# A change to a kernel

A Trainium2 kernel in Tile. Each change is traced through the code before it is run; then its result is given, and at the end why.

## The inputs

From the reference program:

~~~python
D_MODEL = 1024
BATCH = 1
SEQ = 256
DEPTH = 2
GRID_W = 64
CTX_LEN = 256
ROPE_BASE = 10000.0
N_MOD = 6
MLA_HEADS = 8
MLA_Q_RANK = 256
MLA_KV_RANK = 128
MLA_NOPE = 64
MLA_ROPE = 32
MLA_V = 64
MLA_SCALE = (MLA_NOPE + MLA_ROPE) ** -0.5
Q_BLOCK = 128
RET_HEADS = 8
RET_DK = 64
RET_DV = 64
RET_CHUNK = 128
DN_HEADS = 8
DN_DK = 128
DN_DV = 128
DN_CONV = 5
DN_CHUNK = 64
PEER_HEADS = 8
PEER_KEYS = 128
PEER_N = PEER_KEYS * PEER_KEYS
PEER_QDIM = 256
PEER_TOPK = 16
PEER_BLOCK = 128
DEEPNORM_ALPHA = (2 * DEPTH) ** 0.25
DEEPNORM_BETA = (8 * DEPTH) ** -0.25
N_EVEN = (DEPTH + 1) // 2
N_ODD = DEPTH // 2
AR_SIZES = (MLA_Q_RANK, MLA_KV_RANK, MLA_ROPE, RET_HEADS * RET_DK, RET_HEADS * RET_DK, RET_HEADS * RET_DV, RET_HEADS * RET_DV)
AR_IN = MLA_Q_RANK + MLA_KV_RANK + MLA_ROPE + 2 * RET_HEADS * RET_DK + 2 * RET_HEADS * RET_DV
AR_OUT = MLA_HEADS * MLA_V + RET_HEADS * RET_DV
DN_IN = 2 * DN_HEADS * DN_DK + 2 * DN_HEADS * DN_DV + 4 * DN_HEADS
~~~

The reference program's inputs, by name, type and shape:

~~~text
x: float32 [1, 256, 1024]
c: float32 [1, 1024]
ctx: float32 [1, 256, 1024]
c_ctx: float32 [1024]
ada_w: float32 [2, 1024, 6144]
ada_b: float32 [2, 6144]
ln1_g: float32 [2, 1024]
ln1_b: float32 [2, 1024]
ln2_g: float32 [2, 1024]
ln2_b: float32 [2, 1024]
ar_w_in: float32 [1, 1024, 2464]
mla_q_norm: float32 [1, 256]
mla_w_uq: float32 [1, 256, 768]
mla_kv_norm: float32 [1, 128]
mla_w_ukv: float32 [1, 128, 1024]
ret_gn_g: float32 [1, 512]
ar_w_out: float32 [1, 1024, 1024]
dn_w_in: float32 [1, 1024, 4128]
dn_conv: float32 [1, 5, 3072]
dn_a_log: float32 [1, 2, 8]
dn_dt_bias: float32 [1, 2, 8]
dn_norm_g: float32 [1, 128]
dn_w_out: float32 [1, 1024, 1024]
peer_w_q: float32 [2, 1024, 2048]
peer_k1: float32 [2, 8, 128, 128]
peer_k2: float32 [2, 8, 128, 128]
peer_u: float32 [2, 16384, 1024]
peer_v: float32 [2, 16384, 1024]
~~~

## The kernel

This version passes the check below. Parts that the changes do not touch are left out, as marked.

~~~python
# ... lines 1 to 6 stand in the diff
from concourse import mybir
F32 = mybir.dt.float32
F32R = mybir.dt.float32r
F16 = mybir.dt.float16
I32 = mybir.dt.int32
U32 = mybir.dt.uint32
AF = mybir.ActivationFunctionType
ALU = mybir.AluOpType
AX = mybir.AxisListType
PSUM = bass.MemoryType.PSUM
DRAM = bass.MemoryType.DRAM
P = 128
D = 1024
KD = D // P
T = 256
NTB = T // P
T2 = 2 * T
ALPHA = math.sqrt(2.0)
MLA_SCALE = 96.0 ** -0.5
NH = 8
NE = 128
TOPK = 16
OH = 16
WG = 32
# ... lines 31 to 36 stand in the diff
def _consts():
    c = {}
    c["ident"] = np.eye(P, dtype=np.float32)
    def rope(dim):
        n = dim // 4
        inv = 10000.0 ** (-np.arange(n, dtype=np.float64) / n)
        row = np.repeat(np.arange(T // 64), 64).astype(np.float64)
        col = np.tile(np.arange(64), T // 64).astype(np.float64)
        ang = np.concatenate([row[:, None] * inv, col[:, None] * inv], axis=-1)
        return np.cos(ang).T, np.sin(ang).T
    cos, sin = rope(32)
    cosf = np.concatenate([cos, cos])
    sinf = np.concatenate([-sin, sin])
    qt = np.zeros((P, 2 * T))
    qt[:64] = 1.0
    qt[64:96, :T] = 1.0
    qt[64:96, T:] = cosf
    qt[96:, T:] = sinf
    c["ropeq"] = qt.astype(np.float32)
    kt = np.zeros((P, 2 * T))
    kt[64:, :T] = 1.0
    kt[0:32, T:] = kt[32:64, T:] = sinf
    kt[64:96, T:] = kt[96:, T:] = cosf
    c["ropek"] = kt.astype(np.float32)
    cos, sin = rope(64)
    c["rcos"] = np.tile(np.concatenate([cos, cos]), (2, 1)).astype(np.float32)
    c["rsin"] = np.tile(np.concatenate([-sin, sin]), (2, 1)).astype(np.float32)
    perm = np.zeros((P, P), np.float32)
    for m in range(P):
        perm[(m // 64) * 64 + (m % 64 + 32) % 64, m] = 1.0
    c["perm"] = perm
    lg = np.log1p(-np.exp2(-5.0 - np.arange(NH)))[:, None, None]
    t = np.arange(T, dtype=np.float64)
    dself = np.exp(np.abs(t[None, :] - t[:, None])[None] * lg) * 0.125
    dctx = (np.exp((T + t[None, :] - t[:, None])[None] * lg) + np.exp((T - t[None, :] + t[:, None])[None] * lg)) * 0.125
    def lay(d):
        return np.ascontiguousarray(d.reshape(NH, NTB, P, T).transpose(0, 2, 1, 3)).astype(np.float32)
    c["dself"], c["dctx"] = lay(dself), lay(dctx)
    blk = np.zeros((P, P), np.float32)
    blk[:64, :64] = blk[64:, 64:] = 1.0 / 64
    c["blk"] = blk
    half = np.zeros((P, 2), np.float32)
    half[:64, 0] = half[64:, 1] = 1.0
    c["half"] = half
    i = np.arange(P)
    c["gt"] = (i[:, None] > i[None, :]).astype(np.float32)
    c["le"] = (i[:, None] <= i[None, :]).astype(np.float32)
    c["lt"] = (i[:, None] < i[None, :]).astype(np.float32)
    c["ge"] = (i[:, None] >= i[None, :]).astype(np.float32)
    q = i // 32
    c["own"] = (q[:, None] == np.arange(4)[None, :]).astype(np.float32)
    c["par"] = (q[:, None] % 2 == np.arange(2)[None, :]).astype(np.float32)
    c["nxt"] = np.stack([(q[:, None] + s == np.arange(4)[None, :]) & (q[:, None] % 2 == (1 - s) // 2) for s in (1, -1)], 1).astype(np.float32)
    return c
SMALL = {"ident": [P], "gt": [P], "le": [P], "lt": [P], "ge": [P], "own": [4], "par": [2], "nxt": [2, 4], "half": [2],
         "ada_c": [2, 6, KD], "ln_c": [2, 2, 2, KD], "q_norm": [2], "kv_norm": [1], "gn_g": [4],
         "dn_conv": [24, 5], "dn_al": [16], "dn_dt": [16], "dn_ng": [1]}
def _kmaj(w):
    k, n = w.shape
    return np.ascontiguousarray(w.reshape(k // P, P, n).transpose(1, 0, 2))
def _chunks(w):
    k, n = w.shape
    return np.ascontiguousarray(w.reshape(k // P, P, n // P, P).transpose(2, 1, 0, 3))
def _bcast(v):
    return np.ascontiguousarray(np.broadcast_to(v[None, :], (P, v.shape[0])))
def _cols(v):
    return np.ascontiguousarray(v.reshape(-1, P).T)
def layout(i):
    i = {k: np.asarray(v) for k, v in i.items()}
    a = {}
    x = np.concatenate([i["ctx"][0], i["x"][0]])
    a["x"] = np.ascontiguousarray(x.reshape(4, P, D).transpose(1, 0, 2))
    a["xT"] = _kmaj(np.ascontiguousarray(x.T))
    a["cc"] = np.ascontiguousarray(np.stack([_cols(i["c_ctx"]), _cols(i["c"][0])], -1))
    a["c_row"] = np.ascontiguousarray(np.broadcast_to(np.stack([i["c_ctx"], i["c"][0]]), (P, 2, D)))
    a["ada_w"] = np.ascontiguousarray(i["ada_w"][0, :, :2 * D].reshape(KD, P, 4, 512).transpose(2, 1, 0, 3))
    a["ada_t"] = np.ascontiguousarray(i["ada_w"].transpose(0, 2, 1).reshape(2, 6, KD, P, D))
    a["ada_c"] = np.ascontiguousarray(i["ada_b"].reshape(2, 6, KD, P).transpose(3, 0, 1, 2))
    for n in ("ln1_g", "ln1_b", "ln2_g", "ln2_b"):
        a[n] = np.stack([_bcast(i[n][l]) for l in range(2)])
    a["ln_c"] = np.ascontiguousarray(np.stack([np.stack([np.stack([_cols(i[f"ln{w}_{z}"][l]) for z in "gb"], 1) for w in (1, 2)], 1) for l in range(2)], 1))
    w = i["ar_w_in"][0]
    kr = w[:, 384:416]
    sw = np.concatenate([kr[:, 16:], kr[:, :16]], 1)
    wt = np.concatenate([w[:, :384], sw, sw, kr, kr, w[:, 416:1440], w[:, 1952:2464]], 1)
    a["ar_in"] = _chunks(wt)
    a["ar_rv"] = _kmaj(w[:, 1440:1952])
    uq = i["mla_w_uq"][0].reshape(256, NH, 96)
    r = uq[:, :, 64:]
    uq = np.concatenate([uq, r[:, :, 16:], r[:, :, :16]], -1)
    a["uq"] = _kmaj(uq.reshape(256, NH * P))
    ukv = i["mla_w_ukv"][0]
    a["uk"] = np.ascontiguousarray(ukv)
    a["uv"] = np.ascontiguousarray(ukv.reshape(P, NH, P)[:, :, 64:].reshape(P, 512))
    a["q_norm"] = _cols(i["mla_q_norm"][0])
    a["kv_norm"] = _cols(i["mla_kv_norm"][0])
    a["gn_g"] = _cols(i["ret_gn_g"][0])
    a["ar_out"] = _kmaj(i["ar_w_out"][0])
    w = i["dn_w_in"][0]
    a["dn_in"] = _chunks(w[:, :4096])
    a["dn_ab"] = _kmaj(w[:, 4096:])
    a["dn_conv"] = np.ascontiguousarray(i["dn_conv"][0].reshape(5, 24, P).transpose(2, 1, 0))
    a["dn_al"] = _bcast(i["dn_a_log"][0].reshape(16))
    a["dn_dt"] = _bcast(i["dn_dt_bias"][0].reshape(16))
    a["dn_ng"] = _cols(i["dn_norm_g"][0])
    a["dn_out"] = _kmaj(i["dn_w_out"][0])
    a["p_wq"] = np.stack([_chunks(i["peer_w_q"][l]) for l in range(2)])
    k12 = np.stack([i["peer_k1"], i["peer_k2"]], 2)
    a["p_k"] = np.ascontiguousarray(k12.transpose(0, 4, 1, 2, 3).reshape(2, P, 16, P))
    a["p_u"] = np.ascontiguousarray(i["peer_u"].reshape(2, NE, P, KD, P).transpose(0, 1, 4, 3, 2))
    a["p_v"] = np.ascontiguousarray(i["peer_v"].reshape(2, NE, P, D))
    a.update(_consts())
    a["small"] = np.concatenate([a.pop(n).reshape(P, -1) for n in SMALL], 1)
    return a
def weave(*gens, until=None, steps=1):
    live = list(gens)
    while live:
        for g in list(live):
            if next(g, live) is live:
# ... lines 156 to 170 stand in the diff
    def tile(self, shape, dtype, tag=None, **kw):
        pool, tag, bufs = self.other.get(tag, (self.pool, tag, kw.pop("bufs", None)))
        return pool.tile(shape, dtype, tag=tag, **{**kw, "bufs": bufs})
class Model:
    def __init__(self, nc, tc, a, dbg=None):
        self.nc, self.tc, self.a = nc, tc, a
        self.dbg = dbg or (lambda *x: None)
        self.n = 0
    def pool(self, es, name, bufs=1, space=None, side="left"):
        kw = {} if space is None else {"space": space}
        return es.enter_context(self.tc.tile_pool(name=name, bufs=bufs, side=side, reuse_waits="tile", **kw))
    def mm(self, out, l, r, start=True, stop=True):
        self.nc.tensor.matmul(out, l, r, start=start, stop=stop)
    def mm3(self, out, ls, rs, start, stop):
        m = self.mm
        m(out, ls[0], rs[0], start, False)
        m(out, ls[0], rs[1], False, False)
        m(out, ls[1], rs[0], False, stop)
    def split(self, pool, x, shape, tag, bufs=None, eng=None, hi_eng="act"):
        nc = self.nc
        self.n += 1
        hi = pool.tile(shape, F32R, tag=tag + "h", name=f"{tag}h{self.n}", bufs=bufs)
        lo = pool.tile(shape, F32R, tag=tag + "l", name=f"{tag}l{self.n}", bufs=bufs)
        if hi_eng == "act":
            nc.scalar.activation(hi, x, AF.Copy)
        else:
            nc.vector.tensor_copy(hi, x)
        (eng or nc.vector).tensor_sub(lo, x, hi.bitcast(F32))
        return hi, lo
    def consts(self, es):
        nc = self.nc
        p = self.const = self.pool(es, "const")
        small = p.tile([P, sum(int(np.prod(s)) for s in SMALL.values())], F32, name="small")
        nc.sync.dma_start(small, self.a["small"])
        self.c, at = {}, 0
        for n, s in SMALL.items():
            v = small[:, at:at + int(np.prod(s))]
            at += int(np.prod(s))
            if len(s) > 1:
                names = [f"d{i}" for i in range(len(s))]
                v = v.rearrange(f"p ({' '.join(names)}) -> p {' '.join(names)}", **dict(zip(names, s)))
            self.c[n] = v
        ones = p.tile([P, P], F32, name="c_ones")
        nc.vector.memset(ones, 1.0)
        self.c["ones"] = ones
        it = p.tile([P, P], F16, name="c_iota")
        nc.gpsimd.iota(it, pattern=[[1, P]], base=0, channel_multiplier=0, allow_small_or_imprecise_dtypes=True)
        self.c["iota"] = it
        for nm, v in (("e5", 1e-5), ("e6", 1e-6)):
            t = p.tile([P, 1], F32, name="c_" + nm)
            nc.vector.memset(t, v)
            self.c[nm] = t
        self.mod = {}
        for l in range(2):
            for m in range(6):
                self.mod[l, m] = p.tile([P, KD, 2], F32, name=f"mod{l}{m}")
    def ada_first(self, pool, ps, xT):
        nc = self.nc
        cc = pool.tile([P, KD, 2], F32, name="cc")
        nc.sync.dma_start(cc, self.a["cc"])
        nc.scalar.activation(cc, cc, AF.Silu)
        for m in range(2):
            rows = pool.tile([2, D], F32, tag="adar", name=f"adar{m}", bufs=1)
            for h in range(2):
                g = 2 * m + h
                o = ps.tile([P, 512], F32, tag="ps", name=f"adap{g}")
                for k0 in range(0, KD, 4):
                    w = pool.tile([P, 4, 512], F32, tag="adaw", name=f"adaw{g}{k0}", bufs=3)
                    nc.sync.dma_start(w, self.a["ada_w"][g, :, k0:k0 + 4, :])
                    for k in range(4):
                        self.mm(o[:2, :], cc[:, k0 + k, :], w[:, k, :], k0 + k == 0, k0 + k == KD - 1)
                nc.scalar.copy(rows[:, h * 512:(h + 1) * 512], o[:2, :])
                nc.scalar.dma_start(xT[:, 2 * g:2 * g + 2, :], self.a["xT"][:, 2 * g:2 * g + 2, :])
            o = ps.tile([P, KD, 2], F32, tag="ps", name=f"adat{m}")
            for k in range(KD):
                self.mm(o[:, k, :], rows[:, k * P:(k + 1) * P], self.c["ident"][:2, :2])
            b = self.c["ada_c"][:, 0, m, :].unsqueeze(2).broadcast_to([P, KD, 2])
            nc.vector.scalar_tensor_tensor(self.mod[0, m], o, float(m), b, ALU.add, ALU.add)
    def silu_rows(self, pool):
        t = pool.tile([P, 2, D], F32, name="c_row")
        self.nc.gpsimd.dma_start(t, self.a["c_row"])
        self.nc.scalar.activation(t, t, AF.Silu)
        self.crow = t
    def ada_unit(self, pool, l, m, k, streams):
        nc = self.nc
        self.n += 1
        w = pool.tile([P, D], F32, tag="adat", name=f"adat{l}{m}{k}", bufs=2)
        nc.sync.dma_start(w, self.a["ada_t"][l, m, k])
        for s in streams:
            j = pool.tile([P, D], F16, tag="adaj", name=f"adaj{l}{m}{k}{s}", bufs=1)
            acc = self.mod[l, m][:, k, s:s + 1]
            nc.vector.tensor_tensor_reduce(j, w, self.crow[:, s, :], op0=ALU.mult, op1=ALU.add, scale=1.0, scalar=self.c["ada_c"][:, l, m, k:k + 1], accum_out=acc)
            if m in (1, 4):
                nc.vector.tensor_scalar_add(acc, acc, 1.0)
    def gate_row(self, pool, ps, l, m, s):
        nc = self.nc
        t = pool.tile([P, D], F32, name=f"gate{l}{m}{s}")
        for h in range(2):
            o = ps.tile([P, 512], F32, tag="ps", name=f"adag{l}{m}{s}{h}")
            for k in range(4):
                self.row_bcast(pool, o[:, k * P:(k + 1) * P], self.mod[l, m][:, h * 4 + k, s:s + 1])
            nc.scalar.copy(t[:, h * 512:(h + 1) * 512], o)
        return t
    def row_bcast(self, pool, out, col):
        self.n += 1
        g = pool.tile([P, P], F32, tag="gcol", name=f"gcol{self.n}", bufs=3)
        self.nc.vector.tensor_scalar_mul(g, self.c["ones"], col)
        self.mm(out, g, self.c["ident"])
    def rstd(self, out, x, scale, eps):
        self.nc.scalar.activation(out, x, AF.Sqrt, bias=self.c[eps][:x.shape[0], :], scale=scale)
        self.nc.vector.reciprocal(out, out)
    def rstd_steps(self, pool, out, x, scale, eps, tag):
        nc, V = self.nc, self.nc.vector
        self.n += 1
        a, y, z = (pool.tile(out.shape, F32, tag=tag + n, name=f"{tag}{n}{self.n}", bufs=2) for n in "ayz")
# ... lines 286 to 293 stand in the diff
    def norm_rows(self, pool, l, which, tag=None):
        rows = []
        for z in "gb":
            t = pool.tile([P, D], F32, name=f"l{z}{l}{which}", **({"tag": tag, "bufs": 2} if tag else {}))
            self.nc.gpsimd.dma_start(t, self.a[f"ln{which}_{z}"][l])
            rows.append(t)
        return rows
    def gates(self, pool, ps, l, which, streams):
        return {s: self.gate_row(pool, ps, l, 2 if which == 1 else 5, s) for s in streams}
    def norm(self, pool, x, ys, gate, z=None):
        nc = self.nc
        self.n += 1
        n = self.n
        t = pool.tile([P, D], F32, tag="lnz", name=f"lnz{n}", bufs=2)
        st = pool.tile([P, 2, 6], F32, tag="lnst", name=f"lnst{n}", bufs=2)
        for h in range(2):
            sl = slice(h * 512, (h + 1) * 512)
            nc.vector.tensor_mul(t[:, sl], ys[h], gate[:, sl])
            if z is None:
                nc.vector.scalar_tensor_tensor(t[:, sl], x[:, sl], ALPHA, t[:, sl], ALU.mult, ALU.add)
            else:
                nc.vector.tensor_add(t[:, sl], t[:, sl], z[:, sl])
            nc.vector.bn_stats(st[:, h, :], t[:, sl])
        mv = pool.tile([P, 2], F32, tag="lnmv", name=f"lnmv{n}", bufs=2)
        nc.vector.bn_aggr(mv, st)
        rs = pool.tile([P, 2], F32, tag="lnrs", name=f"lnrs{n}", bufs=2)
        self.rstd(rs[:, :1], mv[:, 1:2], 1.0, "e5")
        nc.vector.scalar_tensor_tensor(rs[:, 1:], mv[:, 0:1], -1.0, rs[:, :1], ALU.mult, ALU.mult)
        nc.scalar.activation(x, t, AF.Identity, bias=rs[:, 1:], scale=rs[:, :1])
    def affine(self, eng, x, rows):
        eng.tensor_mul(x, x, rows[0])
        eng.tensor_add(x, x, rows[1])
    def modulate(self, pool, ps, l, m, x, s, hs, i0, ln):
        nc = self.nc
        sl = slice(i0 * P, (i0 + 2) * P)
        g, b = (self.c["ln_c"][:, ln[0], ln[1] - 1, z, :] for z in range(2))
        sc = pool.tile([P, KD], F32, tag="msc", name=f"msc{l}{m}{s}", bufs=2)
        sh = pool.tile([P, KD], F32, tag="msh", name=f"msh{l}{m}{s}", bufs=2)
        nc.vector.tensor_mul(sc, self.mod[l, m + 1][:, :, s], g)
        nc.vector.tensor_mul(sh, self.mod[l, m + 1][:, :, s], b)
        nc.vector.tensor_add(sh, sh, self.mod[l, m][:, :, s])
        for k in range(KD):
            self.n += 1
            o = ps.tile([P, 512], F32, tag="ps", name=f"xt{self.n}")
            for i in range(2):
                nc.tensor.transpose(o[:, i * P:(i + 1) * P], x[2 * s + i][:, k * P:(k + 1) * P], self.c["ident"])
            t = pool.tile([P, T], F32, tag="hf", name=f"hf{self.n}", bufs=3)
            nc.vector.tensor_scalar(t, o[:, :T], sc[:, k:k + 1], sh[:, k:k + 1], ALU.mult, ALU.add)
            nc.scalar.copy(hs[0][:, k, sl], t)
            (nc.gpsimd if k % 2 else nc.vector).tensor_sub(hs[1][:, k, sl], t, hs[0][:, k, sl].bitcast(F32))
    def norm_modulate(self, pool, ps, ln, mod, x, streams, ys, gates, hs, zs=None):
        l, m = mod
        def norms(s, y):
            for tb in (2 * s, 2 * s + 1):
                self.norm(pool, x[tb], y[tb], gates[s], zs and zs[tb])
        y = {2 * streams[0] + i: ys(2 * streams[0] + i) for i in range(2)}
        norms(streams[0], y)
        for i, s in enumerate(streams):
# ... lines 352 to 357 left out
    def mixer0(self, open_x, open_h):
        nc, a, c = self.nc, self.a, self.c
        es, eq, eh, ew, ep = (ExitStack() for _ in range(5))
# ... lines 361 to 494 left out
        with ExitStack() as e2:
# ... lines 496 to 502 left out
            weave(low(), pipe([key()] + [ret_proj(j) for j in range(4, 16)], 2), units())
            weave(ret_v())
# ... lines 505 to 625 left out
        rest = pipe([retain(hp) for hp in range(4)], 2)
        weave(pipe([attend(h) for h in range(NH)], 3), until=rest)
        ea.close()
        with ExitStack() as e2:
            p = self.pool(e2, "m0o", 1, side="right")
            w = []
            for k in range(KD):
# ... lines 633 to 635 left out
                next(rest, None)
            weave(rest)
# ... lines 638 to 651 left out
            rows = self.gates(p, ps, 0, 1, (0, 1))
# ... lines 653 to 660 left out
    def route(self, l, hs, parts, ps, first, pd, early):
# ... lines 662 to 666 left out
        V = p.tile([P, nb, NH, 2, TOPK], F32, name=f"V{l}")
        I = p.tile([P, nb, NH, 2, TOPK], U32, name=f"I{l}")
        SC = p.tile([P, nb, NH, TOPK], F32, name=f"SC{l}")
        J = p.tile([P, nb, NH, TOPK], U32, name=f"J{l}")
# ... lines 671 to 718 left out
        def choose(part):
            pr = pipe([project(part, j) for j in range(16)], 2)
            for _ in range(2 * AHEAD):
                next(pr)
                yield
            tp = chain.from_iterable(top(part, j) for j in range(16))
            while True:
# ... lines 726 to 731 left out
        gates, iT, gT = [None] * nb, [None] * nb, [None] * nb
        def decode(part):
            tbs = parts[part]
            n = len(tbs)
            M = n * NH * TOPK
            t0, u = slice(tbs[0], tbs[0] + n), f"{l}{part}"
            g = p.tile([P, n * NH, TOPK], F32, tag="g", bufs=min(2, len(parts)), name="g" + u)
            SCv = SC[:, t0].rearrange("p b h k -> p (b h) k")
            nc.vector.tensor_sub(g, SCv, SCv[:, :, 0:1].broadcast_to([P, n * NH, TOPK]))
            nc.scalar.activation(g, g, AF.Exp)
            gs = p.tile([P, n * NH], F32, tag="gs", bufs=min(2, len(parts)), name="gs" + u)
# ... lines 743 to 745 left out
            nc.vector.tensor_mul(g, g, gs.unsqueeze(2).broadcast_to([P, n * NH, TOPK]))
# ... lines 747 to 763 left out
            If = p.tile([P, n, NH, 2, TOPK], F16, tag="If", bufs=min(2, len(parts)), name="If" + u)
            nc.vector.tensor_copy(If, I[:, t0])
            for i, tb in enumerate(tbs):
                gates[tb] = g[:, i * NH:(i + 1) * NH, :], ra[:, i * P:(i + 1) * P], rb[:, i * P:(i + 1) * P], If[:, i]
        def slots(tb):
            t = f"{l}{tb}"
            g, ra, rb, If = gates[tb]
            tr = ps.tile([P, 512], F32, tag="ps", name="tr" + t)
            for n, r in enumerate((ra, rb)):
# ... lines 773 to 776 left out
                eh = eq.rearrange("p (h k) a -> p h k a", h=NH)
                nc.vector.tensor_tensor(eh, eh, If[:, :, n, :].unsqueeze(2).broadcast_to([P, NH, TOPK, 16]), ALU.mult)
# ... lines 779 to 821 left out
        for part, tbs in enumerate(parts):
            weave(work)
# ... lines 824 to 828 left out
            for _ in range(lead):
# ... lines 830 to 832 left out
            for i, tb in enumerate(tbs):
                if i + 1 < len(tbs):
                    slots(tbs[i + 1])
                weave(spread(tb, *SHARE[part + 1 == len(parts)]), until=work)
        weave(work)
        es.close()
        return wd
    class Dense:
# ... lines 841 to 844 left out
        def early(self, es, ps):
            self.pg = self.m.pool(es, f"gelu{self.l}", 1)
            return chain.from_iterable(self.act(c, ps, "ps") for c in range(self.ring))
# ... lines 848 to 860 left out
        def run(self, wd, done, pool, psa, psv, fill, sums=None, ready=None):
# ... lines 862 to 897 left out
            for c0 in [*range(0, NE - 2 * G, G), NE - 2 * G]:
                group = []
                for c in range(c0, c0 + G if c0 < NE - 2 * G else NE):
                    if c >= done:
                        weave(self.act(c, psa, "act", False))
# ... lines 903 to 918 left out
    def deltanet(self, hs, next_h, open_x, ahead, xt, ps):
# ... lines 920 to 926 left out
        vd = self.dram.tile([4, P, NH, P], F32, name="vd")
        p = self.pool(es, "dn", 1, side=side)
        kT = p.tile([P, NH, T2], F32, name="kT")
        sm = {n: p.tile([P, 4, 16], F32, name=n) for n in ("g", "beta", "negc", "sfx", "tot")}
        ew = ExitStack()
        pv = self.pool(ew, "dnv", 2)
# ... lines 933 to 938 left out
        def gates(pw, pv):
            w = pv.tile([P, KD, 32], F32, tag="wab", name="wab", bufs=1)
            nc.sync.dma_start(w, a["dn_ab"])
            ws = self.split(pv, w, [P, KD, 32], "ab", bufs=1)
            al, dt = c["dn_al"], c["dn_dt"]
            nc.scalar.activation(al, al, AF.Exp)
            nc.vector.tensor_scalar_mul(al, al, -1.0)
            xa, xb, y, t2 = (pw.tile([P, 4, 16], F32, name="sp" + n, bufs=1) for n in "abcd")
            o = ps.tile([P, 512], F32, tag="ps", name="abp")
            for k in range(KD):
                self.mm3(o[:32, :], (ws[0][:, k, :], ws[1][:, k, :]), (hs[0][:, k, :], hs[1][:, k, :]), k == 0, k == KD - 1)
            ab = pw.tile([32, 4, P], F32, name="abT", bufs=1)
            nc.scalar.copy(ab, o[:32, :].rearrange("p (b t) -> p b t", b=4))
            yield
            o = ps.tile([P, 4, 32], F32, tag="ps", name="abt")
            for tb in range(4):
                nc.tensor.transpose(o[:, tb, :], ab[:, tb, :], c["ident"][:32, :32])
            nc.vector.tensor_add(xa, o[:, :, :16], dt.unsqueeze(1).broadcast_to([P, 4, 16]))
            nc.scalar.activation(xb, o[:, :, 16:], AF.Exp, scale=-1.0)
            nc.vector.tensor_scalar_add(xb, xb, 1.0)
            nc.vector.reciprocal(sm["beta"], xb)
            nc.vector.tensor_scalar_mul(t2, xa, -1.0)
            nc.vector.tensor_tensor(y, xa, t2, ALU.min)
            nc.scalar.activation(y, y, AF.Exp)
            nc.vector.tensor_scalar_add(t2, y, 2.0)
            nc.vector.reciprocal(t2, t2)
            nc.vector.tensor_mul(y, y, t2)
            nc.vector.tensor_mul(t2, y, y)
            f = sm["g"]
            nc.vector.memset(f, 2.0 / 17)
            for n in range(15, 0, -2):
                nc.vector.tensor_mul(f, f, t2)
                nc.vector.tensor_scalar_add(f, f, 2.0 / n)
            nc.vector.tensor_mul(f, f, y)
            nc.vector.scalar_tensor_tensor(f, xa, 0.0, f, ALU.max, ALU.add)
            nc.vector.tensor_mul(f, f, al.unsqueeze(1).broadcast_to([P, 4, 16]))
            for _ in range(8):
                yield
            for n, (mf, mb) in (("negc", ("le", "ge")), ("sfx", ("gt", "lt")), ("tot", ("ones", "ones"))):
                o = ps.tile([P, 512], F32, tag="ps", name="ds" + n)
                ov = o[:, :64].rearrange("p (b u) -> p b u", b=4)
                for d, m in enumerate((mf, mb)):
                    self.mm(ov[:, :, d * 8:d * 8 + 8], c[m], sm["g"][:, :, d * 8:d * 8 + 8])
                nc.scalar.activation(sm[n], ov, AF.Exp)
            nc.vector.tensor_scalar_mul(sm["negc"], sm["negc"], -1.0)
        cw = c["dn_conv"]
        def heads(kind, h0, pool, bufs):
            n = f"{kind}{h0}"
            t0 = T if kind in (0, 3) else 0
            ns = 1 if kind in (0, 3) else 2
            N = T2 - t0
            nb = N // P
            if kind < 3:
                cv = pool.tile([P, 2, N], F32, tag="cv", name="cv" + n, bufs=bufs)
            for i in range(2):
                j = kind * 8 + h0 + i
                ws = weights(a["dn_in"][j], f"{j}")
                o = ps.tile([P, 512], F32, tag="ps", name=f"dz{j}")
                step = T if kind == 1 and h0 < 4 else N
                for s in range(0, N, step):
                    sl = slice(t0 + s, t0 + s + step)
                    for k in range(KD):
                        self.mm3(o[:, s:s + step], (ws[0][:, k, :], ws[1][:, k, :]), (hs[0][:, k, sl], hs[1][:, k, sl]), k == 0, k == KD - 1)
                if kind == 3:
                    t = pv.tile([P, N], F32, tag="gt", name=f"gt{j}", bufs=2)
                    nc.scalar.activation(t, o[:, :N], AF.Tanh, scale=0.5)
                    nc.vector.scalar_tensor_tensor(gT[:, h0 + i, :], t, 1.0, o[:, :N], ALU.add, ALU.mult)
                    yield
                    continue
                xp = pv.tile([P, 2, T + 4], F32, tag="xp", name=f"xp{j}")
                nc.vector.memset(xp[:, :, 0:2], 0.0)
                nc.vector.memset(xp[:, :, T + 2:], 0.0)
                nc.scalar.copy(xp[:, :ns, 2:T + 2], o[:, :N].rearrange("p (s t) -> p s t", s=ns))
                co = cv[:, i, :].rearrange("p (s t) -> p s t", s=ns)
                nc.scalar.activation(co, xp[:, :ns, 0:T], AF.Copy, scale=cw[:, j, 0:1])
                for q in range(1, 5):
                    nc.vector.scalar_tensor_tensor(co, xp[:, :ns, q:q + T], cw[:, j, q:q + 1], co, ALU.mult, ALU.add)
                if i == 0:
# ... lines 1017 to 1027 stand in the diff
                    for tb in range(4):
                        nc.tensor.transpose(o[:, tb, :], cv[:, i, tb * P:(tb + 1) * P], c["ident"])
                    nc.scalar.mul(st[:, i], o, 0.5)
                    nc.sync.dma_start(vd[:, :, h0 + i, :].rearrange("b p d -> p b d"), st[:, i])
# ... lines 1032 to 1037 stand in the diff
                    self.mm(o[:, i * nb + tb:i * nb + tb + 1], sq[:, i, tb * P:(tb + 1) * P], c["ones"][:, :1])
            r = pv.tile([P, 2, nb], F32, tag=f"r{nb}", name="dr" + n, bufs=3)
            self.rstd_steps(pv, r, o[:, :2 * nb].rearrange("p (i b) -> p i b", i=2), 1.0, 4e-6, f"r{nb}")
            yield
            for i in range(2):
                h = h0 + i
                o = ps.tile([P, 512], F32, tag="ps", name=f"qb{n}{i}")
                for tb in range(nb):
                    self.row_bcast(pv, o[:, tb * P:(tb + 1) * P], r[:, i, tb:tb + 1])
                if kind == 0:
                    nc.vector.scalar_tensor_tensor(qT[:, h, :], cv[:, i, :], P ** -0.5, o[:, :T], ALU.mult, ALU.mult)
                else:
                    nc.vector.tensor_mul(kT[:, h, :], cv[:, i, :], o)
        def decay(pool, tg, h0, d, n, tag, bufs):
            mr, ml = (("le", "gt"), ("ge", "lt"))[d]
            u = slice(d * 8 + h0, d * 8 + h0 + 4)
            rg = pool.tile([P, 4, P], F32, tag="rg", name="rg" + n, bufs=2)
            nc.gpsimd.tensor_tensor(rg, c[mr].unsqueeze(1).broadcast_to([P, 4, P]), sm["g"][:, tg, u].unsqueeze(2).broadcast_to([P, 4, P]), ALU.mult)
            o = ps.tile([P, 512], F32, tag="ps", name="gd" + n)
            self.mm(o, c[ml], rg.rearrange("p u i -> p (u i)"))
            E = pool.tile([P, 4, P], F32, tag=tag, name="E" + n, bufs=bufs)
            nc.scalar.activation(E, o.rearrange("p (u i) -> p u i", u=4), AF.Exp)
            nc.gpsimd.tensor_mul(E, E, c[mr].unsqueeze(1).broadcast_to([P, 4, P]))
            return E, rg
        class Inverse:
            pass
        def inv_rows(I, h0):
            I.sc1 = self.dram.tile([32, P, 32], F32, name=f"sc1{h0}")
            I.sc2 = self.dram.tile([32, P, 32], F32, name=f"sc2{h0}")
            for tg in range(4):
                tsl = slice(tg * P, (tg + 1) * P)
                es4 = [decay(pi, tg, h0, d, f"{tg}{h0}{d}", "E", 2)[0] for d in range(2)]
                yield
                kk = ps.tile([P, 4, P], F32, tag="ps", name=f"kk{tg}{h0}")
                for i in range(4):
                    self.mm(kk[:, i, :], kT[:, h0 + i, tsl], kT[:, h0 + i, tsl])
                for d in range(2):
                    for i in range(4):
                        ui = d * 8 + h0 + i
                        nc.vector.scalar_tensor_tensor(I.BT[:, tg, d * 4 + i, :], kk[:, i, :], sm["beta"][:, tg, ui:ui + 1], es4[d][:, i, :], ALU.mult, ALU.mult)
                dg = pi.tile([P, 8, 32], F32, tag="dg", name=f"dg{tg}{h0}", bufs=2)
                db = pi.tile([P, 4, 32], F32, tag="db", name=f"db{tg}{h0}", bufs=2)
                for b in range(4):
                    sl = slice(b * 32, b * 32 + 32)
                    nc.scalar.copy(dg[sl, :4], I.BT[sl, tg, :4, sl])
                    nc.scalar.copy(db[sl], I.BT[sl, tg, 4:, sl])
                nc.vector.transpose(dg[:, 4:].rearrange("p u c -> p (u c)"), db.rearrange("p u c -> p (u c)"))
                nc.sync.dma_start(I.sc1[tg * 8:(tg + 1) * 8].rearrange("u p c -> p u c"), dg)
                yield
        def inv_solve(I, h0):
            L = pi.tile([P, 32, 32], F32, tag="sv", name=f"L{h0}", bufs=5)
            nc.sync.dma_start(L.rearrange("p r c -> p (r c)"), I.sc1.rearrange("m (b r) c -> (m b) (r c)", b=4))
            Tt = pi.tile([P, 32, 32], F32, tag="sv", name=f"Tt{h0}", bufs=5)
            nc.gpsimd.memset(Tt, 0.0)
            nc.gpsimd.memset(Tt.rearrange("p r c -> p (r c)")[:, ::33], 1.0)
            tm = pi.tile([P, 32, 32], F32, tag="sv", name=f"tm{h0}", bufs=5)
            for b in range(31):
                n, m = b + 1, 31 - b
                tv = tm.rearrange("p r c -> p (r c)")[:, :n * m].rearrange("p (r c) -> p r c", r=n)
                nc.vector.tensor_tensor(tv, L[:, b:b + 1, b + 1:].broadcast_to([P, n, m]), Tt[:, :n, b:b + 1].broadcast_to([P, n, m]), ALU.mult)
                nc.vector.tensor_sub(Tt[:, :n, b + 1:], Tt[:, :n, b + 1:], tv)
                if b % 3 == 2:
                    yield
            nc.sync.dma_start(I.sc2.rearrange("m (b r) c -> (m b) (r c)", b=4), Tt.rearrange("p r c -> p (r c)"))
            r1 = I.r1 = pi.tile([P, 4, 8, 32], F32, tag="sv", name=f"r1{h0}", bufs=5)
            nc.sync.dma_start(r1.rearrange("p b u c -> p (b u) c"), I.sc2.rearrange("m p c -> p m c"))
            yield
            yield
            r2 = I.r2 = pi.tile([P, 4, 8, 32], F32, tag="sv", name=f"r2{h0}", bufs=5)
            nc.vector.transpose(r2.rearrange("p b u c -> p (b u c)"), r1.rearrange("p b u c -> p (b u c)"))
        def inv_join(I, h0, tg, d):
            TD, TX = ((I.r2, I.r1)[z][:, tg, d * 4:d * 4 + 4, :] for z in (d, 1 - d))
            BT = I.BT[:, tg, d * 4:d * 4 + 4, :]
            u0 = d * 8 + h0
            u = slice(u0, u0 + 4)
            n = f"{h0}{tg}{d}"
            def ji(b, w):
                j, i = slice(b, b + w), slice(b + w, b + 2 * w)
                return (i, j) if d else (j, i)
            def spread(out, x, mask):
                w = mask.shape[1]
                nc.vector.tensor_tensor(out.rearrange("p u (b c) -> p u b c", c=32), x, mask.unsqueeze(1).unsqueeze(3).broadcast_to([P, 4, w, 32]), ALU.mult)
            O = pj.tile([P, 4, P], F32, tag="O", name="O" + n, bufs=4)
            spread(O, BT.rearrange("p u (b c) -> p u b c", c=32), c["nxt"][:, d, :])
            spread(X[:, tg, u, :], TX.unsqueeze(2).broadcast_to([P, 4, 4, 32]), c["own"])
            TC = pj.tile([P, 4, 64], F32, tag="TC", name="TC" + n, bufs=6)
            spread(TC, TD.unsqueeze(2).broadcast_to([P, 4, 2, 32]), c["par"])
            yield
            Y = pj.tile([P, 4, 32], F32, tag="Y", name="Y" + n, bufs=3)
            o = ps.tile([P, 4, 32], F32, tag="ps", name="y" + n)
            for q in range(4):
                self.mm(o[:, q, :], O[:, q, :], TD[:, q, :])
            nc.scalar.copy(Y, o)
            yield
            o = ps.tile([P, 4, P], F32, tag="ps", name="x" + n)
            o2 = ps.tile([P, 4, 32], F32, tag="ps", name="t" + n)
            for q in range(4):
                self.mm(o2[:, q, :], X[:, tg, u0 + q, :], Y[:, q, :])
                self.mm(o[:32, q, :], Y[:, q, :], X[:, tg, u0 + q, :])
            for b in (0, 64):
                j, i = ji(b, 32)
                cc = slice(32, 64) if d else slice(0, 32)
                nc.vector.tensor_scalar_mul(TC[i, :, cc], o2[i, :, :], -1.0)
                nc.scalar.mul(X[j, tg, u, i], o[:32, :, i], -1.0)
            yield
            j, i = ji(0, 64)
            Y = pj.tile([P, 4, 64], F32, tag="Y2", name="Z" + n, bufs=3)
            o = ps.tile([P, 4, 64], F32, tag="ps", name="yy" + n)
            for q in range(4):
                self.mm(o[i, q, :], BT[j, q, i], TC[j, q, :])
            nc.scalar.copy(Y[i], o[i])
            yield
            o = ps.tile([P, 4, 64], F32, tag="ps", name="xx" + n)
            for q in range(4):
                self.mm(o[j, q, :], Y[i, q, :], X[i, tg, u0 + q, i])
            nc.scalar.mul(X[j, tg, u, i], o[j], -1.0)
        def joins(I, h0):
            return pipe([inv_join(I, h0, tg, d) for tg in range(4) for d in range(2)], 6)
# ... lines 1156 to 1167 stand in the diff
        ew.close()
        h = next_h()
        ex = ExitStack()
        pc = self.pool(ex, "dnc", 1)
        S = pc.tile([P, 16, P], F32, name="S")
        X = pc.tile([P, 4, 16, P], F32, name="X")
        def queries(tb, h0):
            tg = 2 + tb
            es4 = []
            for d in range(2):
                n = f"q{tb}{h0}{d}"
                u = slice(d * 8 + h0, d * 8 + h0 + 4)
                E, rg = decay(px, tg, h0, d, n, "E", 3)
                es4.append(E)
                o = ps.tile([P, 512], F32, tag="ps", name="gr" + n)
                self.mm(o, c["ones"], rg.rearrange("p u i -> p (u i)"))
                nc.scalar.activation(QD[:, tb, u, :], o.rearrange("p (u i) -> p u i", u=4), AF.Exp)
                nc.gpsimd.tensor_mul(QD[:, tb, u, :], QD[:, tb, u, :], qT[:, h0:h0 + 4, tb * P:(tb + 1) * P])
                yield
            qk = ps.tile([P, 4, P], F32, tag="ps", name=f"qk{tb}{h0}")
            for i in range(4):
                self.mm(qk[:, i, :], kT[:, h0 + i, tg * P:(tg + 1) * P], qT[:, h0 + i, tb * P:(tb + 1) * P])
            for d in range(2):
                u = slice(d * 8 + h0, d * 8 + h0 + 4)
                nc.vector.tensor_mul(AT[:, tb, u, :], qk, es4[d])
            yield
        def recur(s, d, h0):
            for step in range(NTB):
                tb = step if d == 0 else NTB - 1 - step
                tg = 2 * s + tb
                tsl = slice(tg * P, (tg + 1) * P)
                u0 = d * 8 + h0
                u = slice(u0, u0 + 4)
                n = f"{s}{step}{d}{h0}"
                zero = s == 0 and step == 0
                last = s == 1 and step == NTB - 1
                if not last:
                    o = ps.tile([P, 4, P], F32, tag="ps", name="kt" + n)
                    for q in range(4):
                        nc.tensor.transpose(o[:, q, :], kT[:, h0 + q, tsl], c["ident"])
                    kd = pc.tile([P, 4, P], F32, tag="kd", name="kd" + n, bufs=4)
                    nc.vector.tensor_mul(kd, o, sm["sfx"][:, tg, u].unsqueeze(2).broadcast_to([P, 4, P]))
                vt = pc.tile([P, 4, P], F32, tag="vt", name="vt" + n, bufs=4)
                nc.sync.dma_start(vt, vd[tg, :, h0:h0 + 4, :])
                if zero:
                    R = vt
                else:
                    o = ps.tile([P, 4, P], F32, tag="ps", name="ks" + n)
                    for q in range(4):
                        self.mm(o[:, q, :], kT[:, h0 + q, tsl], S[:, u0 + q, :])
                    R = pc.tile([P, 4, P], F32, tag="R", name="R" + n, bufs=3)
                    for q in range(4):
                        nc.vector.scalar_tensor_tensor(R[:, q, :], o[:, q, :], sm["negc"][:, tg, u0 + q:u0 + q + 1], vt[:, q, :], ALU.mult, ALU.add)
                    yield
                o = ps.tile([P, 4, P], F32, tag="ps", name="tr" + n)
                for q in range(4):
                    self.mm(o[:, q, :], X[:, tg, u0 + q, :], R[:, q, :])
                vn = pc.tile([P, 4, P], F32, tag="vn", name="vn" + n, bufs=4)
# ... lines 1226 to 1249 left out
        weave(inv_solve(IB, 4), until=ja, steps=2)
        weave(ja)
        weave(joins(IB, 4), *[recur(0, d, 0) for d in range(2)])
        ei.close()
        ex2 = ExitStack()
        oT = self.pool(ex2, "dnot", 1, side=side).tile([P, NH, T], F32, name="oT")
# ... lines 1256 to 1258 left out
        weave(*[recur(0, d, 4) for d in range(2)], pipe([queries(tb, h0) for h0 in (0, 4) for tb in range(NTB)], 2))
        weave(*[recur(1, d, h0) for h0 in (0, 4) for d in range(2)])
# ... lines 1261 to 1270 left out
        yh = po.tile([P, NH, T], F32R, name="yh", bufs=1)
        yl = po.tile([P, NH, T], F32R, name="yl", bufs=1)
        gate = self.gates(pn, ps, 1, 1, (1,))
# ... lines 1274 to 1303 left out
        weave(pipe([gated(h) for h in range(0, NH, 2)], 3))
# ... lines 1305 to 1309 left out
def build(nc, tc, a, out, dbg=None, upto="all"):
    es = ExitStack()
    with es:
# ... lines 1313 to 1356 left out
        def prepare():
            ea.close()
            kept.update(m.gates(m.pool(ed, "ln0", 1, side="right"), psm, 0, 2, (0, 1)))
# ... lines 1360 to 1384 left out
        with ed:
# ... lines 1386 to 1394 left out
            gates = m.gates(pn, psm, 1, 2, (1,))
# ... lines 1396 to 1400 left out
            for tb in range(2):
                m.norm(pn, x[2 + tb], last(tb), gates[1])
# ... lines 1403 to 1407 left out
def kernel(**inputs):
    import concourse.bacc as bacc
    from concourse.bass_utils import run_bass_kernel_spmd
    nc = bacc.Bacc("TRN2", target_bir_lowering=False, num_devices=1)
    arrays = layout(inputs)
    aps = {n: nc.dram_tensor(n, v.shape, mybir.dt.from_np(v.dtype), kind="ExternalInput").ap() for n, v in arrays.items()}
    out = nc.dram_tensor("out_0_dram", (T, D), F32, kind="ExternalOutput").ap()
# ... lines 1415 to 1418 left out
~~~

## The check

Each version is built for the chip and then run in the instruction-level simulator with its race detector on. The run must end, and the outputs must be finite and agree with the reference within bounds. A version can fail by a data race, a semaphore race, a deadlock, NaN or inf, wrong values, a read of memory that it has not written, or a refusal by the build. The simulator fills memory that was never written with NaN and refuses most reads of bytes that still belong to an earlier tile. Tile gives a tile its slot at its first write; tiles of one tag take their slots in the order in which the code first writes them, while other ready work may be reordered; a deadlock over slots is found when the kernel is built.

## Change 1, to the kernel above

~~~diff
--- before.py
+++ after.py
@@ -1,6 +1,6 @@
 import math
 from contextlib import ExitStack
-from itertools import chain
+from itertools import chain, count
 import numpy as np
 import concourse.bass as bass
 import concourse.tile as tile
@@ -31,6 +31,7 @@
 WC = 4
 EARLY = 14
 LEAD = 15
+KLEAD = 18
 SHARE = (4, 13), (5, 12)
 SB = 2
 AHEAD = 1
@@ -156,15 +157,21 @@
                 live.remove(g)
         for _ in range(steps if until is not None else 0):
             next(until, None)
-def pipe(gens, width):
+def pipe(gens, width, every=1):
     gens, live = list(gens), []
-    while gens or live:
-        if gens and len(live) < width:
+    for n in count():
+        if not gens and not live:
+            return
+        if gens and len(live) < width and n % every == 0:
             live.append(gens.pop(0))
         for g in live[::-1]:
             if next(g, live) is live:
                 live.remove(g)
             yield
+def after(n, gen):
+    for _ in range(n):
+        yield
+    yield from gen
 class Tags:
     def __init__(self, pool, **other):
         self.pool, self.other = pool, other
@@ -286,8 +293,8 @@
         V.tensor_scalar(a, x, scale, eps, ALU.mult, ALU.add)
         V.tensor_single_scalar(z.bitcast(U32), a.bitcast(U32), 1, ALU.logical_shift_right)
         V.tensor_scalar(y.bitcast(U32), z.bitcast(U32), -1.0, float(0x5F3759DF), ALU.mult, ALU.add)
-        for i in range(4):
-            o = out if i == 3 else y
+        for i in range(3):
+            o = out if i == 2 else y
             V.tensor_mul(z, y, y)
             V.scalar_tensor_tensor(z, z, -0.5, a, ALU.mult, ALU.mult)
             V.scalar_tensor_tensor(o, z, 1.5, y, ALU.add, ALU.mult)
@@ -1017,11 +1024,12 @@
                     yield
             if kind == 3:
                 return
+            yield
             t = pv.tile([P, 2, N], F32, tag="sq", name="dth" + n, bufs=2)
             nc.scalar.activation(t, cv, AF.Tanh, scale=0.5)
             nc.vector.scalar_tensor_tensor(cv, t, 1.0, cv, ALU.add, ALU.mult)
-            yield
             if kind == 2:
+                yield
                 st = pv.tile([P, 2, 4, P], F32, tag="sq", name="vst" + n, bufs=2)
                 for i in range(2):
                     o = ps.tile([P, 4, P], F32, tag="ps", name=f"dtr{n}{i}")
@@ -1032,6 +1040,7 @@
                 return
             sq = pv.tile([P, 2, N], F32, tag="sq", name="dsq" + n, bufs=2)
             nc.scalar.activation(sq, cv, AF.Square)
+            yield
             o = ps.tile([P, 512], F32, tag="ps", name="dss" + n)
             for i in range(2):
                 for tb in range(nb):
@@ -1156,12 +1165,12 @@
         IA, IB = Inverse(), Inverse()
         with ExitStack() as ek:
             pk = self.pool(ek, "dnk", 1, side=side)
-            weave(pipe([heads(1, h0, pk, 4) for h0 in range(0, NH, 2)], 4), gates(pk, pv))
+            rest = after(KLEAD, pipe([heads(kind, h0, pv, 3) for kind in (3, 2, 0) for h0 in range(0, NH, 2)], 3, 2))
+            weave(pipe([heads(1, h0, pk, 4) for h0 in range(0, NH, 2)], 4, 2), gates(pk, pv), until=rest)
         ei = ExitStack()
         pi = self.pool(ei, "dni", 1, side=side)
         for I, h0 in ((IA, 0), (IB, 4)):
             I.BT = pi.tile([P, 4, 8, P], F32, name=f"BT{h0}")
-        rest = pipe([heads(kind, h0, pv, 3) for kind in (3, 2, 0) for h0 in range(0, NH, 2)], 3)
         weave(inv_rows(IA, 0), until=rest, steps=1)
         weave(inv_solve(IA, 0), inv_rows(IB, 4), until=rest, steps=1)
         weave(rest)
~~~

### Trace

1. The diff, hunk by hunk.
- The import gains `count`.
- A constant `KLEAD = 18` appears.
- `pipe` gains `every`, and a generator `after(n, gen)` appears.
- `rstd_steps` goes from four Newton trips to three, with tiles `a`, `y`, `z` and `out`.
- In `heads`, the yield after the tanh product moves before `t`, and kind 2 keeps a second yield. Tag `sq` (two slots in `pv`) and tag `cv` are involved.
- A yield now stands between the `Square` into `sq` and the `dss` matmuls.
- `rest` is created before the key weave, delayed by 18 steps and driven as its `until`; both pipes get `every=2`. Pools `pk`, `pv`, `pi` and `ps` are involved, as are `gT`, `qT` and `vd`.

2. `pipe`. Can the new loop end early, spin for ever or drop a generator?
- With `every=1`, `n % every == 0` always holds, and the return fires exactly where `while gens or live` ended. Other callers keep their sequence.
- With `every=2`, an odd trip with `live` empty yields nothing and moves to the next even trip, which starts a generator.
- When `live` is full on an even trip, the start slips by two trips. Nothing is lost.
- `count` comes from the import, and no printed line rebinds `count` or `after`.

3. Newton trips. Does `range(3)` still write `out`, and accurately enough?
- `o = out if i == 2 else y`, so trips 0 and 1 write `y` and trip 2 writes `out`. `out` is written once.
- The seed is off by about 3.4 %. The seed's integer arithmetic runs in fp32 (the Trainium skill gives VectorE an fp32 ALU, exact below 2^24), so its pattern near 2^30 is rounded by some tens of units. That is about 1e-5 relative, far below 3.4 %.
- The error maps as 1.5 e²: 3.4e-2, 1.8e-3, 4.6e-6, 3e-11. The third result is already at fp32 rounding, so the fourth trip added nothing. The values hold.

4. Key schedule by hand. A kind 1 generator has these steps:
 - s1: i=0 projection and convolution;
 - s2: i=1;
 - s3: `dth`, product, `dsq`;
 - s4: `dss` matmuls and `r`;
 - s5: `qb` and the end.

 `pipe` yields after each step, also after the last, so four generators give 20 yields. Starts fall on trips 0, 2, 4 and 6. A generator lives five trips, so at most three are live against four `cv` slots in `pk`.

5. Slots of `sq`. `dsq` now stays live across a yield; can two slots starve?
- Generator A writes `dthA` and `dsqA` on trip 2 and its `dss` matmuls follow on trip 3. B does the same on trips 4 and 5.
- Code order is therefore `dthA, dsqA, dss A, dthB, dsqB, dss B`. When `dthB` needs a slot, the matmuls that free `dsqA` precede it in the code.
- `dsqA` itself takes the second slot beside `dthA`. No tile waits on an instruction behind it.

6. What of `rest` in that window?
- The weave runs one `next(rest)` per round. The key pipe takes 20 rounds plus one that discovers the end, and `gates` is over well before: two printed spots yield, once and eight times.
- 18 rounds go to the bare yields of `after`. Rounds 19, 20 and 21 run three real steps: the first `(3, 0)` generator with i=0, the same with i=1, then on trip 2 the second, `(3, 2)`, with i=0.
- All three are kind 3. They touch `ws`, a `dz` PSUM tile, `gt` and `gT`, and neither `sq` nor `cv`. The `dz` tile is read by the Tanh and the product in the same step, so no PSUM tile is held across a yield there.

7. Kinds 2 and 0 later, in the rest pipe of width 3.
- Kind 2: s3 writes `dth` and consumes it in the product; s4 writes `vst` from `dtr` and ends after the store to `vd`. Kind 0 has five steps like kind 1.
- Starts are an even number of trips apart, so while one generator is on s4 another is on s2 or s6, never on s3. A `dsq` pending over a yield is therefore not joined by another generator's `dth` before its `dss`.
- At the change of kinds: kind 2 started on trip r has s4 on r+3; kind 0 started on r+2 has `dth` on r+4. The order is again release before need.
- For `vst` the release is the DMA's completion, which depends only on the store. Three live generators match the three `cv` slots in `pv`.

8. Other held tiles. `r` (three slots per `r{nb}`) is written on s4 and last read on s5. `o` of `dss` is taken and read on s4. `xp` is finished inside its step. `gcol` has three slots, each read by the matmul that follows its write. None is stretched by the change.

9. Pools. Does `rest` outlive something it uses?
- Its heads take `pv` for `cv`, while `pk` is given only to kind 1 and as `pw` of `gates`. `weave` runs both to their end before `ek` closes. The suspended `(3, 0)` and `(3, 2)` generators hold nothing of `pk`.
- `pv` lives until `ew.close()`, after `weave(rest)`.
- Does an early start raise the peak? Above `pv`, `pk` holds 4 × 4096 B of `cv` and about 3 KiB from `gates`. `pi` holds 2 × 16384 B of `BT` and 5 × 4096 B of `sv`, and it already stood beside all of `pv`. The larger case is unchanged.

10. Names and first reads. `gT`, `qT` and `weights` are defined in lines left out. The whole stretch from `IA, IB` to `ew.close()` is printed and defines none of them, so they exist before the key weave. `hs` is read whole by kind 1 ahead of the new readers. `sm` and `kT` are still complete before `inv_rows`, since the key weave ends first.

11. Ordering of `vd`. The stores are all issued by the end of `weave(rest)`, and `recur` reads `vd` afterwards. `vd` is a DRAM tile whose dependencies are tracked. The new yield before the `dss` matmuls only delays a tracked read of `sq`. No operand changes engine or memory, so no legality question opens.

12. Weighing. No fault was found. The riskiest new access is the `dsq` tile kept live over a yield in a two-slot tag; `n % every == 0` with `every=2` closes it, since it puts each `dss` ahead of the next `dth`. What remains is the unseen body of `weights` and the slot count of `ps`. The forecast is that the version passes.

Verdict before the run: it passes the check (chance of passing: 90 in 100).

### Result

The version passed the check.

## Why change 1 passed

A near version produced NaN or inf:

~~~text
NonfiniteError: vd_16175 has 65536 nan elements, 100%
~~~

From that version to this one:

~~~diff
--- before.py
+++ after.py
@@ -32,5 +32,5 @@
 EARLY = 14
 LEAD = 15
-KLEAD = 15
+KLEAD = 18
 SHARE = (4, 13), (5, 12)
 SB = 2
@@ -1166,6 +1166,6 @@
         with ExitStack() as ek:
             pk = self.pool(ek, "dnk", 1, side=side)
-            rest = pipe([heads(kind, h0, pv, 3) for kind in (3, 2, 0) for h0 in range(0, NH, 2)], 3, 2)
-            weave(pipe([heads(1, h0, pk, 4) for h0 in range(0, NH, 2)], 4, 2), gates(pk, pv), until=after(KLEAD, rest))
+            rest = after(KLEAD, pipe([heads(kind, h0, pv, 3) for kind in (3, 2, 0) for h0 in range(0, NH, 2)], 3, 2))
+            weave(pipe([heads(1, h0, pk, 4) for h0 in range(0, NH, 2)], 4, 2), gates(pk, pv), until=rest)
         ei = ExitStack()
         pi = self.pool(ei, "dni", 1, side=side)
~~~

The place most easily broken is the lifetime of the shared generator. `rest` is driven as `until` in the key `weave`, then again in the two inverse weaves and in `weave(rest)`.

The near version passed `until=after(KLEAD, rest)`, a wrapper held only by that call. After 15 bare yields the wrapper stands in `yield from gen`. The key pipe gives 20 yields and ends on round 21, so rounds 16 to 21 drive `rest`. When `weave` returns, the wrapper loses its last reference and Python closes it, which also closes the `rest` it delegates to. Later calls, `next(until, None)` and `weave(rest)`, then find an exhausted generator and stay silent. The six steps run were of kind 3 only, so no kind 2 head stored into `vd`.

The message fits: 65536 = 128 × 4 × 128, the size of one read `vd[tg, :, h0:h0 + 4, :]`, all NaN.

The passing line is `rest = after(KLEAD, pipe(...))`: the name keeps the wrapper itself alive, suspended after three real steps, and the later weaves resume it. The deciding rule is Python's generator closing; the code and the message show its effect. `KLEAD = 18` alone would likely not have helped, since 18 is also below 21 (not run).

On a chip. No chip run of this version is shown, and a pass in the simulator leaves that open.

The trace in hindsight. The pass was called, but not on the real risk. Step 9 asked "Does `rest` outlive something it uses?" and looked only at pools; whether `rest` survives the return of the key `weave` was never asked. Step 11's "The stores are all issued by the end of `weave(rest)`" is true, yet it rests on that unasked point.

Step 12 ranks only accesses: neither run shown refutes "The riskiest new access is the `dsq` tile". Its list of what remains is incomplete, since it leaves out the hold on the wrapped generator, which broke the near version. Step 7 is false in "s6": no generator has a sixth step, and one started two trips earlier is over by then, so its conclusion stands.

Recounted and right: 20 yields and 21 rounds, three real steps after 18, and the three Newton trips. Step 10 inferred definitions from left-out lines; the pass settles those and the doubt over `weights` and the `ps` slots.

To carry over. When a change wraps a generator in `yield from` and drives it across several weaves, check that the object bound to the lasting name is the wrapper; a temporary wrapper that has entered its `yield from` closes the inner generator when the call that holds it returns, and `next(until, None)` hides it.
